# A change to a kernel

A Trainium2 kernel in raw Bass. Each change is traced through the code before it is run; then its result is given, and at the end why.

## The inputs

From the reference program:

~~~python
D_MODEL = 1024
BATCH = 1
SEQ = 1024
DEPTH = 2
N_A = max(1, DEPTH // 2)
N_B = DEPTH - N_A
D_CONV = D_MODEL
CONV_K = 3
N_HEADS = 16
HEAD_DIM = D_MODEL // N_HEADS
D_ATTN = N_HEADS * HEAD_DIM
Q_BLOCK = 128
EPS = 1e-6
DEPTH_2 = 1
HEAD_DIM_2 = 64
SWA_HEADS = 8
SWA_KV_HEADS = 2
SWA_GROUP = SWA_HEADS // SWA_KV_HEADS
WINDOW = 128
DIFF_HEADS = 4
DIFF_VDIM = 2 * HEAD_DIM_2
BLOCK = 128
D_FF = 2816
CONV_WIDTH = 3
RMS_EPS = 1e-6
NEG_INF = -1e30
SWA_Q = SWA_HEADS * HEAD_DIM_2
SWA_KV = SWA_KV_HEADS * HEAD_DIM_2
DIFF_QK = DIFF_HEADS * 2 * HEAD_DIM_2
DIFF_V = DIFF_HEADS * DIFF_VDIM
IN_COLS = SWA_Q + 2 * SWA_KV + 2 * DIFF_QK + DIFF_V + 2 * D_MODEL
_drawn_inputs = setup_inputs
def setup_inputs(seed=0):
    out = dict(first_inputs(seed))
    for name, value in second_inputs(seed + 1).items():
        if name != "x":
            out[name + "_2"] = value
    return out
def setup_inputs(seed=0):
    import zlib
    import numpy as np
    out = dict(_drawn_inputs(seed))
    spreads = {}
    factors = {'a_mod_b': 3.803,
     'a_norm_g': 3.612,
     'kv_mod_b': 8.0,
     'kv_norm_g': 8.0,
     'b_mod_b': 8.0,
     'b_norm_g': 8.0,
     'final_norm_g': 2.803,
     'norm1_g_2': 8.0,
     'swa_sinks_2': 200.0,
     'diff_subln_g_2': 45.981,
     'norm2_g_2': 8.0,
     'conv_b_2': 25.121,
     'final_g_2': 22.742}
    for name, (base, spread) in spreads.items():
        noise = np.random.default_rng([zlib.crc32(name.encode()), seed]).standard_normal(out[name].shape)
        drawn = base * np.exp(spread * noise) if base else spread * noise
        out[name] = __import__('jax').numpy.asarray(drawn.astype(out[name].dtype))
    for name, factor in factors.items():
        out[name] = (out[name] * factor).astype(out[name].dtype)
    return out
~~~

## The kernel

This version passes the check below. Parts that the changes do not touch are left out, as marked.

~~~python
from contextlib import ExitStack
import numpy as np
import concourse.bass as bass
from concourse import mybir
F32 = mybir.dt.float32
F32R = mybir.dt.float32r
ALU = mybir.AluOpType
ACT = mybir.ActivationFunctionType
AX_X = mybir.AxisListType.X
P = 128
T = 1024
D = 1024
KC = D // P
HALF = T // 2
NQ = HALF // P
NT = T // P
DH = 64
HEADS = 16
# ... lines 19 to 33 left out
MODS = [("a_mod_w", 0, 0), ("a_mod_w", 1, 0), ("a_mod_w", 2, 0), ("kv_mod_w", 0, 0), ("kv_mod_w", 1, 0),
# ... lines 35 to 94 left out
QK = 4
P1, P2, P6, P5, P7, P4, P3 = range(7)
TURN_LAG, VALUE_LAG, ROWS_LAG, BACK_LAG, OUT_LAG = 4, 7, 8, 9, 10
# ... lines 98 to 117 left out
def stick_item(n):
    return n // NT, STICK_ORDER[n % NT]
def stick_pieces():
    return [(n, p) for n in range(HEADS * NT) for p in range(stick_item(n)[1] // NQ + 1)]
STICK_ITEMS = HEADS * NT
STICK_PIECES = stick_pieces()
def head_done(e):
    return e // NT if 0 <= e < STICK_ITEMS and e % NT == NT - 1 else None
# ... lines 126 to 131 left out
def stick_turns():
    turns = []
    for t in range(STICK_ITEMS + OUT_LAG + 2):
        n = t - TURN_LAG
        if 0 <= n < STICK_ITEMS:
            turns += [("a", n, p) for p in range(stick_item(n)[1] // NQ + 1)]
# ... lines 138 to 140 left out
STICK_TURNS = stick_turns()
STICK_PLACE = {turn: c for c, turn in enumerate(STICK_TURNS)}
SWA_STEPS = 2 * SWA_HEADS
# ... lines 144 to 148 left out
PAIRS, PROBS = 3, 3
# ... lines 150 to 199 left out
        before = [used[b] for b in takes if used[b] is not None]
# ... lines 201 to 207 left out
def program(nc, a, out, known):
    names = {}
    ctx = ExitStack()
    with ctx:
# ... lines 212 to 214 left out
        KIB = 1024
        AT_X, AT_A, AT_B = base, base + 32 * KIB, base + 96 * KIB
        AT_W = base + 160 * KIB
        AT_M = AT_W + 24 * KIB
        AT_C = AT_M + 20 * KIB
        def at(name, offset, shape, dt=F32):
            return nc.alloc_sbuf_tensor_at(name, [P] + shape, dt, offset=offset)
# ... lines 222 to 251 left out
        a_T = [[at("a_T0", AT_M + 18 * KIB, [2, 2 * P])], [at("a_T1", AT_M, [4, 2 * P])],
# ... lines 253 to 279 left out
        PS = ctx.enter_context(nc.psum_tensor("PS", [P, 8, HALF], F32))
# ... lines 281 to 384 left out
        pe_done, act_done, dve_done, pool_done = sem("pe_done"), sem("act_done"), sem("dve_done"), sem("pool_done")
# ... lines 386 to 412 left out
        def step(s, *name, by=1):
            total[id(s)] = now(s) + by
            if name:
                names[name] = now(s)
        def at(*name):
            return known.get(name, 0)
# ... lines 419 to 437 left out
        EPS_COL, SILU_C, GS, SINK, LAM = 0, 1, 17, 25, 33
# ... lines 439 to 452 left out
        def second_loads(sp):
# ... lines 454 to 464 left out
                elif q < 3:
                    sp.wait_ge(pe_done, at("sec_S", 4 * q + 7, 0))
                else:
                    former, fm = diff_map(q - 3)
                    sp.wait_ge(pe_done, at("sec_S", SWA_STEPS + NT * former + NT - 1, fm))
                rows = slice((1 + j) * P + m * DH, (1 + j) * P + m * DH + DH)
                for hf in range(2):
                    dup(slot, hf, rows, ("k_in", "diff", q, hf), slice(hf * HALF, (hf + 1) * HALF))
            def swa_keys_values(g):
                if g:
                    sp.wait_ge(pe_done, at("seven", U_IN2, LAST_IN2, P3))
                dup(g, 0, slice(g * DH, (g + 1) * DH), ("k_in", "swa", g), slice(0, T))
                for e in range(2):
                    dst = vals[2 * g + e][:].rearrange("p (b s d) -> p b s d", b=NT, s=2)[:, :, e, :]
                    src = va_dram.rearrange("p (b s d) -> p b s d", b=NT, s=2)[:, :, g, :]
                    sp.dma_start(dst, src).then_inc(v_in[g], 16)
                    step(v_in[g], "v_in", "swa", g, by=16)
            def diff_value(j):
                x = 8 * j + 7
                sp.wait_ge(pe_done, at("sec_pv", x, second_pieces(x) - 1))
                sp.dma_start(vals[2 * (j % 2)][:], vd_dram[j]).then_inc(v_in[j % 2], 16)
                step(v_in[j % 2], "v_in", "diff", j, by=16)
            def queries(c):
                for e in range(2):
                    for part in range(2):
                        sp.dma_start(opA[part * DH:(part + 1) * DH, e, c, :].bitcast(F32),
                                     q2_dram[part, c * P + e * DH:c * P + (e + 1) * DH, :]).then_inc(q_in[c], 16)
                        step(q_in[c], "q_in", c, by=16)
            def query_half(c, e, hf):
                t = slice(hf * HALF, (hf + 1) * HALF)
                for part in range(2):
                    sp.dma_start(opA[part * DH:(part + 1) * DH, e, c, t].bitcast(F32),
                                 q2_dram[part, c * P + e * DH:c * P + (e + 1) * DH, t]).then_inc(q_half[c][hf], 16)
                    step(q_half[c][hf], "q_half", c, hf, by=16)
            def branch_weights(n):
                u = U_BRANCH + n
                for w, col0, row0, chunks, k0 in source(u):
                    src = w[row0:row0 + chunks * P, col0:col0 + P].rearrange("(k p) n -> p k n", p=P)
                    sp.dma_start(branch_raw(n)[:, k0:k0 + chunks, :], src).then_inc(w_in[u % 2], 16)
                    step(w_in[u % 2], "w_in", u, by=16)
            sp.wait_ge(in2_stored[0], at("in2_stored", U_IN2 + 16))
            sp.wait_ge(in2_stored[1], at("in2_stored", U_IN2 + 17))
            sp.wait_ge(pe_done, at("seven", U_IN2, LAST_IN2, P1))
            for c in range(4):
                for e in range(2):
                    query_half(c, e, 0)
            sp.wait_ge(pe_done, at("seven", U_IN2, LAST_IN2, P7))
            sp.wait_ge(dve_done, at("seven_w", U_IN2, LAST_IN2, P3))
            query_half(0, 0, 1)
            swa_keys_values(0)
            sp.wait_ge(pe_done, at("seven", U_IN2, LAST_IN2, P4))
            query_half(0, 1, 1)
            for c in range(1, 4):
                for e in range(2):
                    query_half(c, e, 1)
            sp.wait_ge(pe_done, at("seven", U_IN2, LAST_IN2, P3))
            swa_keys_values(1)
            for j in range(DIFF_HEADS):
                queries(4 + j)
            diff_keys(1)
            diff_keys(0)
            diff_value(0)
            diff_keys(2)
            for row in range(2):
                sp.wait_ge(in2_stored[row], at("in2_stored", in2_unit(LAST_IN2, row)))
            for n in range(2):
                branch_weights(n)
            for n in EARLY_GATES:
                sp.dma_start(gates[:, n, :], gate_dram[n]).then_inc(gates_in, 16)
                step(gates_in, "gates_in", by=16)
            for j in range(1, DIFF_HEADS):
                diff_value(j)
                diff_keys(2 * j + 1)
                if j < DIFF_HEADS - 1:
                    diff_keys(2 * j + 2)
        def turn_v(pe, u):
            pe.wait_ge(act_done, at("vt", u))
            if u not in FIRST_V:
                pe.wait_ge(act_done, at("v_hi", u - 1))
            for kb in range(NT):
# ... lines 545 to 550 stand in the diff
            first = STICK_BANK[n % NT] * HALF
            return PS[:].rearrange("p b t -> p (b t)")[:, first:first + (stick_item(n)[1] + 1) * P]
        def stick_z_former(n):
            return n - STICK_BANK_BACK[n % NT]
        def stick_pe(pe):
            def scores(n):
                h, i = stick_item(n)
                s = h % 2
                if n % NT == 0:
                    pe.wait_ge(head_in[h % 2], at("head_in", h))
                if n == 0:
                    pe.wait_ge(pool_done, at("stick_consts"))
                if stick_z_former(n) >= 0:
                    pe.wait_ge(dve_done, at("stick_scan", stick_z_former(n)))
                for k0 in range(0, (i + 1) * P, HALF):
                    width = min(HALF, (i + 1) * P - k0)
                    z = stick_z(n)[:, k0:k0 + width]
                    k = hin[:, s, 0, k0:k0 + width]
                    last = k0 + width == (i + 1) * P
                    pe.matmul(z, hin[:, s, 1, i * P:(i + 1) * P], k, start=True, stop=False)
                    ins = pe.matmul(z, hin[:, s, 2, i * P:(i + 1) * P], k, start=False, stop=True)
                    if last:
                        ins = pe.matmul(z[:, width - P:width], ident_r[:], mask_r[:], start=False, stop=True,
                                        skip_group_check=True)
                ins.then_inc(pe_done, 1)
                step(pe_done, "stick_s", n)
            def turn_free(c):
# ... lines 578 to 584 stand in the diff
                    c = STICK_PLACE["a", n, p]
                    turn_free(c)
                    for kb in stick_kbs(n, p):
                        ins = pe.transpose(PS[:, 4 + c % 2, (kb - NQ * p) * P:(kb - NQ * p + 1) * P],
                                           beta[n % BETAS][:, kb * P:(kb + 1) * P], ident[:])
                    ins.then_inc(pe_done, 1)
                    step(pe_done, "stick_T", n, p)
            def values(n):
                h, i = stick_item(n)
# ... lines 594 to 600 stand in the diff
                    ins = pe.matmul(PS[:, 6 + s, i * DH:(i + 1) * DH],
                                    a_T[i // 2][kb // NQ][:, kb % NQ, n % 2 * P:n % 2 * P + P],
                                    pair_v[j % 2][:, kb, s, :], start=(kb == 0), stop=(kb == i), skip_group_check=True)
                ins.then_inc(pe_done, 1)
                step(pe_done, "stick_v", n)
            def turn_back(j, hf):
                c = STICK_PLACE["o", j, hf]
                turn_free(c)
                pe.wait_ge(dve_done, at("stick_rows", 2 * j + 1))
                for b in range(NQ):
                    ins = pe.transpose(PS[:, 4 + c % 2, b * P:(b + 1) * P],
                                       rows_o[:, NQ * hf + b, :, :].rearrange("p s d -> p (s d)"), ident[:])
                ins.then_inc(pe_done, 1)
                step(pe_done, "stick_back", j, hf)
            pe.wait_ge(reader(U_BOUT - 1), at("free", U_BOUT - 1))
            pe.wait_ge(reader(U_BOUT - 2), at("free", U_BOUT - 2))
            pe.wait_ge(act_done, at("v_hi", U_QZ - 1))
            for n in range(STICK_ITEMS + OUT_LAG + 2):
                if n < STICK_ITEMS:
                    scores(n)
                if 0 <= n - VALUE_LAG < STICK_ITEMS:
                    values(n - VALUE_LAG)
                if 0 <= n - TURN_LAG < STICK_ITEMS:
                    turn(n - TURN_LAG)
                if pair_done(n, BACK_LAG):
                    turn_back(*pair_done(n, BACK_LAG))
        def piece_width(x, p):
            return HALF if x < SWA_STEPS else (min(NQ * p + NQ, diff_item(x)[1] + 1) - NQ * p) * P
        def turn_bank(c):
            return 4 + c % 2
        def copy_slot(x, p):
            return aT[:, COPY_PLACE[x, p] % 4, 0:piece_width(x, p)]
        def second_pe(pe):
            def swa_scores(x):
                n, hf = divmod(x, 2)
                if x % 4 < 2:
                    pe.wait_ge(q_half[n // 2][hf], at("q_half", n // 2, hf))
                if x % 8 == 0:
                    pe.wait_ge(k_in[n // 4][0], at("k_in", "swa", n // 4))
                if x >= 2:
                    pe.wait_ge(dve_done, at("sec_p", x - 2, 0))
                for b in range(NQ):
                    i = NQ * hf + b
                    pieces = [(0, (i - 1) * P, 2 * P)] if i else [(0, 0, P), (P, 0, P)]
                    for at0, k0, width in pieces:
                        dst = PS[:, 2 * (x % 2) + b // 2, (b % 2) * 2 * P + at0:(b % 2) * 2 * P + at0 + width]
                        for part in range(2):
                            ins = pe.matmul(dst, opA[:, n % 2, n // 2, i * P:(i + 1) * P],
                                            keys[n // 4][part][:, k0:k0 + width], start=(part == 0), stop=(part == 1))
                ins.then_inc(pe_done, 1)
                step(pe_done, "sec_S", x, 0)
            def diff_scores(x, m):
                j, i = diff_item(x)
                q = 2 * j + 1 - m
                if m and (x - SWA_STEPS) % NT == 0:
                    pe.wait_ge(q_in[(4 + j)], at("q_in", 4 + j))
                if (x - SWA_STEPS) % NT in (0, NQ):
                    pe.wait_ge(k_in[key_slot(q)][(x - SWA_STEPS) % NT // NQ], at("k_in", "diff", q, (x - SWA_STEPS) % NT // NQ))
                if DIFF_FORMER[x] is not None:
                    pe.wait_ge(dve_done, at("sec_p", DIFF_FORMER[x], m))
                else:
                    pe.wait_ge(dve_done, at("sec_p", SWA_STEPS - 1, 0))
                for k0 in range(0, (i + 1) * P, HALF):
                    width = min(HALF, (i + 1) * P - k0)
                    for part in range(2):
                        ins = pe.matmul(PS[:, 2 * m + DIFF_BANK[x] + k0 // HALF, 0:width],
                                        opA[:, m, 4 + j, i * P:(i + 1) * P],
                                        keys[key_slot(q)][part][:, k0:k0 + width], start=(part == 0), stop=(part == 1))
                ins.then_inc(pe_done, 1)
                step(pe_done, "sec_S", x, m)
            def turn_free(c):
                if c >= 2 and TURNS[c - 2][0] is None:
                    pe.wait_ge(act_done, at("sec_ln", TURNS[c - 2][1]))
                elif c >= 2:
                    pe.wait_ge(act_done, at("sec_aT", *TURNS[c - 2]))
            def turn(x):
                pe.wait_ge(dve_done, at("sec_n", x))
                for p in range(second_pieces(x)):
                    c = PLACE[x, p]
                    src = prob[x % PROBS] if x < SWA_STEPS else pair[(x - SWA_STEPS) % PAIRS][0]
                    turn_free(c)
                    for kb in range(piece_width(x, p) // P):
                        ins = pe.transpose(PS[:, turn_bank(c), kb * P:(kb + 1) * P],
                                           src[:, (NQ * p + kb) * P:(NQ * p + kb + 1) * P], ident[:])
# ... lines 685 to 706 left out
            def diff_values(x):
                j, i = diff_item(x)
                h = 2 * j + i // NQ
                if (x - SWA_STEPS) % NT == 0:
                    pe.wait_ge(v_in[j % 2], at("v_in", "diff", j))
                if x == items_of(h)[0]:
                    if j:
                        pe.wait_ge(dve_done, at("sec_o", h - 2))
                    else:
                        pe.wait_ge(dve_done, at("swa_out", 3, h % 2))
                for p in range(second_pieces(x)):
                    pe.wait_ge(act_done, at("sec_aT", x, p))
                    for c in range(piece_width(x, p) // P):
                        kb = NQ * p + c
                        ins = pe.matmul(PS[:, 6 + i // NQ, (i % NQ) * P:(i % NQ + 1) * P],
                                        vals[2 * (j % 2)][:, kb * P:(kb + 1) * P],
                                        copy_slot(x, p)[:, c * P:(c + 1) * P], start=(kb == 0), stop=(kb == i),
                                        skip_group_check=True)
                    ins.then_inc(pe_done, 1)
                    step(pe_done, "sec_pv", x, p)
            def values(t):
                x, h = valued_at(t), half_at(t, RMS_LAG)
                if x is not None and x < SWA_STEPS:
                    swa_values(x)
                elif x is not None:
                    diff_values(x)
                if h is not None:
                    rms(h)
            def rms(h):
                c = PLACE[None, h]
                turn_free(c)
                pe.wait_ge(pool_done, at("sec_sq_eps", h))
                pe.matmul(PS[:, turn_bank(c), :], ones[:], half_tile(h)[:, 0, :], start=True, stop=True).then_inc(pe_done, 1)
                step(pe_done, "sec_ss", h)
            def branch_swa(n, hf):
                pe.wait_ge(pool_done, at("split", U_BRANCH + n))
                if (n, hf) == (0, 0):
                    pe.wait_ge(dve_done, at("swa_out", 3, 1))
                    pe.wait_ge(dve_done, at("sec_p", STEPS - 1, 0))
                for k in range(4):
                    for m, (w, part) in enumerate(((0, 0), (1, 0), (0, 1))):
                        pe.matmul(PS[:, 2 * n + hf, :], branch_part(n, w)[:, k, :], opA[:, part, k, hf * HALF:(hf + 1) * HALF],
                                  start=(k == 0 and m == 0), stop=(k == 3 and m == 2))
            for t in range(SECOND_STEPS):
                x = turned_at(t)
                if x == 0:
                    pe.wait_ge(dve_done, at("block", U_IN2, LAST_IN2, 0, 1))
                if t == STEPS:
                    branch_swa(0, 0)
                if t == STEPS + DIFF_VALUE:
                    branch_swa(0, 1)
                if t < SWA_STEPS:
                    swa_scores(t)
                elif t < STEPS:
                    diff_scores(t, 1)
                    if (t - SWA_STEPS) % NT:
                        diff_scores(t, 0)
                if values_first(t):
                    values(t)
                if x is not None:
                    turn(x)
                if SWA_STEPS <= t < STEPS and (t - SWA_STEPS) % NT == 0:
                    diff_scores(t, 0)
                if not values_first(t):
                    values(t)
            for hf in range(2):
                branch_swa(1, hf)
        def stick_act(act):
            for n in range(STICK_ITEMS + OUT_LAG + 2):
                if n < STICK_ITEMS:
                    w = (stick_item(n)[1] + 1) * P
                    z = stick_z(n)
                    act.wait_ge(pe_done, at("stick_s", n))
                    if n == 0:
                        act.wait_ge(x_out, at("x_out", 0))
                    if n >= BETAS:
                        act.wait_ge(pe_done, at("stick_T", n - BETAS, stick_item(n - BETAS)[1] // NQ))
                    act.activation(beta[n % BETAS][:, 0:w], z, ACT.Sigmoid).then_inc(act_done, 1)
                    step(act_done, "stick_beta", n)
                    act.activation(z, z, ACT.Sigmoid, scale=-1.0).then_inc(act_done, 1)
# ... lines 787 to 802 stand in the diff
                n, hf = divmod(x, 2)
                act.wait_ge(dve_done, at("sec_p", x, 0))
                for b in range(NQ):
                    c = x % 4 * 4 + b
                    p = prob[x % PROBS][:, b * 2 * P:(b + 1) * 2 * P]
                    act.activation(p, p, ACT.Exp, bias=small[:, MX + c:MX + c + 1], scale=-2.0 ** -(n + 1),
                                   accum_out=small[:, RS + c:RS + c + 1]).then_inc(act_done, 1)
                    step(act_done, "sec_e", x, 0)
                c = x % 4 * 4
                act.activation(small[:, RI + c:RI + c + 4], small[:, MX + c:MX + c + 4],
                               ACT.Exp, bias=small[:, SINK + n:SINK + n + 1]).then_inc(act_done, 1)
                step(act_done, "sec_e", x, 0)
            def rows_exp(x):
                w = (diff_item(x)[1] + 1) * P
                if x - 4 >= SWA_STEPS:
                    act.wait_ge(pool_done, at("sec_gd", x - 4))
                for m in (1, 0):
                    c = x % 4 * 4 + m
                    p = pair[(x - SWA_STEPS) % PAIRS][m][:, 0:w]
                    act.wait_ge(dve_done, at("sec_p", x, m))
                    act.activation(p, p, ACT.Exp, bias=small[:, MX + c:MX + c + 1], scale=-1.0,
                                   accum_out=small[:, RS + c:RS + c + 1]).then_inc(act_done, 1)
                    step(act_done, "sec_e", x, m)
            def copies(x):
                for p in range(second_pieces(x)):
                    c = PLACE[x, p]
                    n = COPY_PLACE[x, p]
                    if n >= 4:
                        act.wait_ge(pe_done, at("sec_pv", *COPIES[n - 4]))
                    act.wait_ge(pe_done, at("sec_T", c))
                    act.activation(copy_slot(x, p), PS[:, turn_bank(c), 0:piece_width(x, p)], ACT.Copy).then_inc(act_done, 1)
                    step(act_done, "sec_aT", x, p)
            def swa_high(x):
                n, hf = divmod(x, 2)
                j = n // 2
                act.wait_ge(pe_done, at("sec_pv", x, 1))
                act.activation(opA[:, 0, j, hf * HALF:(hf + 1) * HALF], PS[:, 6 + hf, :], ACT.Copy).then_inc(act_done, 1)
                step(act_done, "swa_hi", j, hf)
            def square(h):
                x = items_of(h)[-1]
                act.wait_ge(pe_done, at("sec_pv", x, second_pieces(x) - 1))
                if h == LAST_HALF:
                    act.wait_ge(dve_done, at("sec_n", STEPS - PAIRS))
                elif h:
                    act.wait_ge(dve_done, at("sec_o", h - 1))
                act.activation(half_tile(h)[:, 0, :], PS[:, 6 + h % 2, :], ACT.Square).then_inc(act_done, 1)
                step(act_done, "sec_sq", h)
            def factor(h):
                act.wait_ge(pe_done, at("sec_ss", h))
                r = half_tile(h)[:, 0, :]
                act.activation(r, PS[:, turn_bank(PLACE[None, h]), :], ACT.Ln, scale=1.0 / P).then_inc(act_done, 1)
                step(act_done, "sec_ln", h)
                act.wait_ge(act_done, at("sec_ln", h))
                act.activation(r, r, ACT.Exp, scale=-0.5).then_inc(act_done, 1)
                step(act_done, "sec_rr", h)
            def diff_high(h):
                j, hf = divmod(h, 2)
                act.wait_ge(dve_done, at("sec_o", h))
                act.activation(opA[:, 0, 4 + j, hf * HALF:(hf + 1) * HALF], half_tile(h)[:, 1, :], ACT.Copy).then_inc(act_done, 1)
                step(act_done, "sec_ohi", h)
            for t in range(SECOND_STEPS):
                x = turned_at(t)
                if values_first(t) and t < STEPS:
                    rows_exp(t)
                if half_at(t, RMS_LAG) is not None:
                    factor(half_at(t, RMS_LAG))
                if x is not None:
                    copies(x)
                if t < SWA_STEPS:
                    exps(t)
                elif not values_first(t):
                    rows_exp(t)
                y = valued_at(t - 1)
                if y is not None and y < SWA_STEPS and y % 4 >= 2:
                    swa_high(y)
                if squared_at(t) is not None:
                    square(squared_at(t))
# ... lines 880 to 885 stand in the diff
                if j:
                    dve.wait_ge(pool_done, at("stick_out", j - 1, 0))
                dve.wait_ge(dve_done, now(dve_done))
                dve.tensor_copy(rows_o[:, :, s, :], PS[:, 6 + s, :].rearrange("p (b d) -> p b d", d=DH)).then_inc(dve_done, 1)
                step(dve_done, "stick_rows", h)
            def finish(j, hf):
                dve.wait_ge(pe_done, at("stick_back", j, hf))
                dve.wait_ge(reader(U_BOUT - 1), at("free", U_BOUT - 1))
                dve.wait_ge(dve_done, now(dve_done))
                dve.tensor_tensor(s_o[:, hf, :], PS[:, 4 + STICK_PLACE["o", j, hf] % 2, :], sz[:, j, hf * HALF:(hf + 1) * HALF],
                                  ALU.mult).then_inc(dve_done, 1)
                step(dve_done, "stick_o", j, hf)
            for n in range(STICK_ITEMS + OUT_LAG + 2):
                if n < STICK_ITEMS:
                    w = (stick_item(n)[1] + 1) * P
                    dve.wait_ge(act_done, at("stick_rest", n))
                    if n >= FACTORS:
                        dve.wait_ge(pool_done, at("stick_a", n - FACTORS))
                    dve.tensor_tensor_scan(rest[n % FACTORS][:, 0:w][:, ::-1], stick_z(n)[:, ::-1],
                                           beta[n % BETAS][:, 0:w][:, ::-1], 1.0, ALU.mult,
                                           ALU.bypass).then_inc(dve_done, 1)
                    step(dve_done, "stick_scan", n)
                if head_done(n - ROWS_LAG) is not None:
# ... lines 909 to 914 stand in the diff
                m = small[:, MX + x % 4 * 4:MX + x % 4 * 4 + 4]
                dve.wait_ge(pe_done, at("sec_S", x, 0))
                dve.wait_ge(pool_done, at("bias_s"))
                if x >= PROBS:
                    dve.wait_ge(pe_done, at("sec_T", last_piece(x - PROBS)))
                else:
                    dve.wait_ge(pool_done, at("seven_sum", U_IN2, LAST_IN2, P3))
                    for row in range(2):
                        dve.wait_ge(act_done, at("in2_used", in2_unit(LAST_IN2, row)))
                for b in range(NQ):
                    k = slice(b * 2 * P, (b + 1) * 2 * P)
                    dve.tensor_tensor_reduce(out=prob[x % PROBS][:, k], in0=bias[:, hf, k],
                                             in1=banks(2 * (x % 2))[:, k], scale=1.0,
                                             scalar=-MASKED * 1e3, op0=ALU.add, op1=ALU.min,
                                             accum_out=m[:, b:b + 1]).then_inc(dve_done, 1)
                    step(dve_done)
                dve.wait_ge(dve_done, now(dve_done))
                dve.tensor_scalar(m, m, 2.0 ** -(n + 1), small[:, NSINK + n:NSINK + n + 1], ALU.mult, ALU.min).then_inc(dve_done, 1)
                step(dve_done, "sec_p", x, 0)
            def diff_probs(x):
                j, i = diff_item(x)
                w = (i + 1) * P
                if (x - SWA_STEPS) % NT == 0:
                    dve.wait_ge(pool_done, at("bias_d"))
                    dve.wait_ge(dve_done, now(dve_done))
                    dve.tensor_scalar(bias[:, 0, :], bias[:, 0, :], 0.25, None, ALU.mult).then_inc(dve_done, 1)
                    step(dve_done)
                for m in (1, 0):
                    bank = 2 * m + DIFF_BANK[x]
                    c = MX + x % 4 * 4 + m
                    d = x - SWA_STEPS
                    dve.wait_ge(pe_done, at("sec_S", x, m))
                    if d >= PAIRS:
                        dve.wait_ge(pe_done, at("sec_T", last_piece(x - PAIRS)))
                    elif d == 0:
                        dve.wait_ge(pe_done, at("sec_pv", SWA_STEPS // 2 - 1, 1))
                    else:
                        dve.wait_ge(pe_done, at("sec_T", last_piece(SWA_STEPS - 1)))
                        if d == 2:
                            dve.wait_ge(pe_done, at("sec_pv", SWA_STEPS - 1, 1))
                    dve.wait_ge(dve_done, now(dve_done))
                    dve.tensor_tensor_reduce(out=pair[(x - SWA_STEPS) % PAIRS][m][:, 0:w], in0=bias[:, 0, T - w:],
                                             in1=PS[:].rearrange("p b t -> p (b t)")[:, bank * HALF:bank * HALF + w],
                                             scale=1.0, scalar=-MASKED * 1e3, op0=ALU.add, op1=ALU.min,
                                             accum_out=small[:, c:c + 1]).then_inc(dve_done, 1)
                    step(dve_done, "sec_p", x, m)
            def swa_norm(x):
                c = x % 4 * 4
                r = small[:, RI + c:RI + c + 4]
                dve.wait_ge(act_done, at("sec_e", x, 0))
                dve.wait_ge(dve_done, now(dve_done))
                dve.tensor_tensor(r, r, small[:, RS + c:RS + c + 4], ALU.add).then_inc(dve_done, 1)
                step(dve_done)
                dve.wait_ge(dve_done, now(dve_done))
                dve.reciprocal(r, r).then_inc(dve_done, 1)
                step(dve_done)
                dve.wait_ge(dve_done, now(dve_done))
                for b in range(NQ):
                    p = prob[x % PROBS][:, b * 2 * P:(b + 1) * 2 * P]
                    dve.tensor_scalar(p, p, r[:, b:b + 1], None, ALU.mult).then_inc(dve_done, 1)
                    step(dve_done, "sec_n", x)
            def combine(x):
                c, w = x % 4 * 4, (diff_item(x)[1] + 1) * P
                r, f = small[:, RI + c + 1:RI + c + 2], small[:, RI + c:RI + c + 1]
                p0, p1 = (pair[(x - SWA_STEPS) % PAIRS][m][:, 0:w] for m in range(2))
                dve.wait_ge(act_done, at("sec_e", x, 0))
                dve.wait_ge(dve_done, now(dve_done))
                dve.reciprocal(r, small[:, RS + c + 1:RS + c + 2]).then_inc(dve_done, 1)
                step(dve_done)
                dve.wait_ge(dve_done, now(dve_done))
                dve.scalar_tensor_tensor(out=f, in0=r, scalar=small[:, LAMS:LAMS + 1], in1=small[:, RS + c:RS + c + 1],
                                         op0=ALU.mult, op1=ALU.mult).then_inc(dve_done, 1)
                step(dve_done)
                dve.wait_ge(dve_done, now(dve_done))
                dve.scalar_tensor_tensor(out=p0, in0=p1, scalar=f, in1=p0, op0=ALU.mult, op1=ALU.add).then_inc(dve_done, 1)
                step(dve_done, "sec_n", x)
            def swa_low(x):
                n, hf = divmod(x, 2)
                j, t = n // 2, slice(hf * HALF, (hf + 1) * HALF)
                dve.wait_ge(act_done, at("swa_hi", j, hf))
# ... lines 995 to 1022 left out
        def _(sp):
# ... lines 1024 to 1064 left out
            def weights(u):
                if not (u < 2 or u - 2 in NO_UNIT):
                    sp.wait_ge(split_by(u - 2), at("split", u - 2))
                for n, (w, col0, row0, chunks, k0) in enumerate(source(u)):
                    src = w[row0:row0 + chunks * P, col0:col0 + P].rearrange("(k p) n -> p k n", p=P)
                    sp.dma_start(w_raw[:, u % 2, k0:k0 + chunks, :], src).then_inc(w_in[u % 2], 16)
# ... lines 1071 to 1075 left out
            def reload(n):
                sp.wait_ge(x_out, at("x_out", n))
                if n == 0:
                    sp.wait_ge(pe_done, at("stick_v", STICK_ITEMS - 1))
# ... lines 1080 to 1084 left out
            def head_loads(h):
# ... lines 1086 to 1104 left out
                if h % 2 == 0:
                    j = h // 2
                    if j >= 2:
                        sp.wait_ge(pe_done, at("stick_v", 2 * NT * (j - 1) - 1))
# ... lines 1109 to 1134 left out
            def seven_load(q, i):
# ... lines 1136 to 1143 left out
                for row in range(2):
                    src = seven_columns(q, i, row)
                    sp.dma_start((w_raw, w_odd)[i % 2][:, row], src.rearrange("(k p) n -> p k n", p=P)).then_inc(seven_in[i % 2], 16)
# ... lines 1147 to 1165 left out
            def row_gains():
                sp.wait_ge(pe_done, at("unit", down_unit(0, 1, KC - 1), 0))
                for e in range(2):
                    src = a["final_g_2"][e * HALF:(e + 1) * HALF].rearrange("(o d) -> o d", o=1)
                    sp.dma_start(g_rows[:, e, HALF:T], src.to_broadcast([P, HALF])).then_inc(g_in, 16)
# ... lines 1171 to 1245 left out
        def _(pool):
# ... lines 1247 to 1305 left out
            def stick_pool():
# ... lines 1307 to 1318 left out
                for n in range(STICK_ITEMS + OUT_LAG + 2):
                    if n < STICK_ITEMS:
                        w = (stick_item(n)[1] + 1) * P
# ... lines 1322 to 1698 left out
        def _(act):
# ... lines 1700 to 1719 left out
            def act_v(u, x):
# ... lines 1721 to 1729 left out
                act.activation(vt[:], banks(bank(u, 0)), ACT.Copy).then_inc(act_done, 1)
                step(act_done, "vt", u)
                names[("free", u)] = names[("vt", u)]
            def act_v_hi(u, x):
# ... lines 1734 to 1737 left out
                act.activation(vplain[:, u % 2, 0, :], banks(4), ACT.Copy).then_inc(act_done, 1)
                step(act_done, "v_hi", u)
            def store_v(u, x, dst):
                act.wait_ge(act_done, at("v_hi", u))
                act.dma_start(dst, vplain[:, u % 2, 0, :]).then_inc(v_stored[u % 2], 16)
                step(v_stored[u % 2], "v_stored", u, by=16)
            def act_part(n, x, shift):
# ... lines 1745 to 1752 left out
                act.activation(opA[:, 0, j, hf * HALF:(hf + 1) * HALF], hn_of(n, x), ACT.Copy).then_inc(act_done, 1)
                step(act_done, "hi", n, x)
            def act_split(u):
# ... lines 1756 to 1764 left out
                act.activation(hi, raw, ACT.Copy).then_inc(act_done, 1)
# ... lines 1766 to 1785 left out
            def act_parts(n, shift):
# ... lines 1787 to 1802 left out
                act.activation(w_hi[:, u % 2], w_raw[:, u % 2], ACT.Copy).then_inc(act_done, 1)
# ... lines 1804 to 1827 left out
            for j in range(KC):
                for hf in range(2):
# ... lines 1830 to 1832 left out
                    act.activation(X[:, j, hf * HALF:(hf + 1) * HALF], PS[:, n % 4, :], ACT.Copy).then_inc(act_done, 1)
# ... lines 1834 to 1842 left out
            for j in range(KC):
                u = U_AIN + 4 * j
                for hf in range(2):
# ... lines 1846 to 1851 left out
                    act.activation(cs[:, hf, :], PS[:, 2 * (u % 2) + hf, :], ACT.Copy).then_inc(act_done, 1)
# ... lines 1853 to 1861 left out
                for hf in range(2):
                    act.wait_ge(dve_done, at("yz", j, hf))
                    act.wait_ge(act_done, now(act_done))
                    act.activation(opB[:, 0, j, hf * HALF:(hf + 1) * HALF], yt[:, hf, :], ACT.Copy).then_inc(act_done, 1)
                    step(act_done, "yh", j, hf)
            act_half_stage("kv", U_KV, KV_SHIFT, ("kv",))
            def weight_high(q, i, which):
# ... lines 1869 to 1885 left out
                act.activation(seven_weight(q, i, which, 0), seven_source(i, which), ACT.Copy).then_inc(act_done, 1)
                step(act_done, "seven_hi", q, i, which)
            def token_high(q, which, c):
# ... lines 1889 to 1892 left out
                act.activation(token_part(which, 0, c), token_sum(which, c), ACT.Copy).then_inc(act_done, 1)
                step(act_done, "token_hi", q, which, c)
            def snap(q, i, n):
# ... lines 1896 to 1909 left out
                act.activation(block_tile(q, i, 1)[:, 0:HALF] if n == 2 else M[1][:, n * HALF:(n + 1) * HALF],
                               PS[:, seven_bank(i, P1), :], ACT.Copy).then_inc(act_done, 1)
                step(act_done, "snap", q, i, n)
            def in2_copy(i, row):
# ... lines 1914 to 1917 left out
                act.activation(block_tile(U_IN2, i, row)[:], banks(bank(u, 0)), ACT.Copy).then_inc(act_done, 1)
                step(act_done, "in2_copy", u)
            def in2_use(i, row):
# ... lines 1921 to 1930 left out
                if kind == "value":
                    act.wait_ge(pe_done, at("v_T", u))
                    first = seven_bank(i, P1) + 2 * row
                    act.activation(in2_plain(row), PS[:, first:first + 2, :], ACT.Copy).then_inc(act_done, 1)
# ... lines 1935 to 1938 left out
                else:
                    act.activation(in2_stage(row, 0), halves_of(tile[:]), ACT.Copy, scale=in2_scale(in2_place(u))).then_inc(act_done, 1)
                    step(act_done, "in2_used", u)
            def in2_store(i, row):
# ... lines 1943 to 1951 left out
                elif in2_kind(u) == "value":
                    dst = va_dram if n == 13 else vd_dram[n - 14]
                    act.dma_start(halves_of(dst), in2_plain(row)).then_inc(in2_stored[row], 16)
# ... lines 1955 to 2023 left out
            def act_hl(u, former, scale):
# ... lines 2025 to 2028 left out
                act.activation(stage[:, u % 2, 0, :], banks(bank(u, 0)), ACT.Copy, scale=scale).then_inc(act_done, 1)
# ... lines 2030 to 2062 left out
            for n in range(KC):
                for hf in range(2):
                    act.wait_ge(dve_done, at("mz", n, hf))
                    act.wait_ge(act_done, now(act_done))
                    act.activation(opB[:, 0, n, hf * HALF:(hf + 1) * HALF], d_o[:, hf, :], ACT.Copy).then_inc(act_done, 1)
                    step(act_done, "mh", n, hf)
            act_half_stage("n2", U_FFN, SHIFT2, ("n2",))
            def first_copies(f, u):
                for hf in range(2):
# ... lines 2072 to 2074 left out
                    act.activation(M[0][:, hf * HALF:(hf + 1) * HALF], PS[:, bank(u, hf), :], ACT.Copy).then_inc(act_done, 1)
# ... lines 2076 to 2082 left out
            def z_high(f, hf):
# ... lines 2084 to 2089 left out
                act.activation(z_part(f, 0, hf), yt[:, hf, :], ACT.Copy).then_inc(act_done, 1)
                step(act_done, "fh", f, hf)
            def z_store(f):
                act.wait_ge(dve_done, at("fl", f, 1))
                act.wait_ge(act_done, at("fh", f, 1))
                for part in range(2):
                    src = opB[:, part, QK + 2 * (f % 2):QK + 2 * (f % 2) + 2, 0:HALF].bitcast(F32)
                    act.dma_start(z_dram[f, part].rearrange("p (h t) -> p h t", h=2), src).then_inc(z_stored[f % 2], 16)
# ... lines 2098 to 2197 left out
        def _(dve):
            def mod_steps(pieces):
                for n in pieces:
# ... lines 2201 to 2203 left out
                    src = SILU_C + 8 * MODS[g][2] + kc
                    c = small[:, src:src + 1]
# ... lines 2206 to 2347 left out
            def first_steps(g, ks):
                for kc in ks:
                    src = SILU_C + 8 * MODS[g][2] + kc
                    c = small[:, src:src + 1]
# ... lines 2352 to 2402 left out
            def conv(src, w, j, kc, hf, bias_col, name):
# ... lines 2404 to 2407 left out
                if b is None:
                    dve.wait_ge(dve_done, now(dve_done))
                    dve.tensor_scalar(o, src[:, t0:t0 + HALF], w_of(2), None, ALU.mult).then_inc(dve_done, 1)
                    step(dve_done)
                else:
                    dve.wait_ge(dve_done, now(dve_done))
                    dve.tensor_scalar(o, src[:, t0:t0 + HALF], w_of(2), b, ALU.mult, ALU.add).then_inc(dve_done, 1)
                    step(dve_done)
                for tap, back in ((1, 1), (0, 2)):
                    lo = max(0, back - t0)
                    dve.wait_ge(dve_done, now(dve_done))
                    dve.scalar_tensor_tensor(out=o[:, lo:], in0=src[:, t0 + lo - back:t0 + HALF - back],
# ... lines 2420 to 2759 left out
~~~

## The check

Each version is built for the chip and then run in the instruction-level simulator with its race detector on. The run must end, and the outputs must be finite and agree with the reference within bounds. A version can fail by a data race, a semaphore race, a deadlock, NaN or inf, wrong values, a read of memory that it has not written, or a refusal by the build. The simulator fills memory that was never written with NaN and refuses most reads of bytes that still belong to an earlier tile.

## Change 1, to the kernel above

~~~diff
--- before.py
+++ after.py
@@ -545,6 +545,8 @@
                 ins = pe.transpose(PS[:, 4 + kb // 4, (kb % 4) * P:(kb % 4 + 1) * P], vt[:, kb * P:(kb + 1) * P], ident[:])
             ins.then_inc(pe_done, 1)
             step(pe_done, "v_T", u)
+        def copied_by(p):
+            return dve_done if p else act_done
         def stick_kbs(n, p):
             return range(NQ * p, min(NQ * p + NQ, stick_item(n)[1] + 1))
         def stick_z(n):
@@ -578,7 +580,7 @@
                 if c >= 2 and STICK_TURNS[c - 2][0] == "o":
                     pe.wait_ge(dve_done, at("stick_o", *STICK_TURNS[c - 2][1:]))
                 elif c >= 2:
-                    pe.wait_ge(act_done, at("stick_hi", *STICK_TURNS[c - 2][1:]))
+                    pe.wait_ge(copied_by(STICK_TURNS[c - 2][2]), at("stick_hi", *STICK_TURNS[c - 2][1:]))
             def turn(n):
                 pe.wait_ge(pool_done, at("stick_a", n))
                 for p in range(stick_item(n)[1] // NQ + 1):
@@ -594,7 +596,8 @@
                 j, s = divmod(h, 2)
                 if n % (2 * NT) == 0:
                     pe.wait_ge(value_in[j % 2], at("value_in", j))
-                pe.wait_ge(act_done, at("stick_hi", n, i // NQ))
+                for p in range(i // NQ + 1):
+                    pe.wait_ge(copied_by(p), at("stick_hi", n, p))
                 if h >= 2 and n % NT == 0:
                     pe.wait_ge(dve_done, at("stick_rows", h - 2))
                 for kb in range(i + 1):
@@ -787,16 +790,15 @@
                     step(act_done, "stick_rest", n)
                 m = n - TURN_LAG
                 if 0 <= m < STICK_ITEMS:
-                    for p in range(stick_item(m)[1] // NQ + 1):
-                        c = STICK_PLACE["a", m, p]
-                        kbs = stick_kbs(m, p)
-                        act.wait_ge(pe_done, at("stick_T", m, p))
-                        if m >= NT:
-                            act.wait_ge(pe_done, at("stick_v", m - NT))
-                        dst = a_T[stick_item(m)[1] // 2][p][:, 0:len(kbs), m % 2 * P:m % 2 * P + P]
-                        src = PS[:, 4 + c % 2, 0:len(kbs) * P].rearrange("p (k q) -> p k q", q=P)
-                        act.activation(dst, src, ACT.Copy).then_inc(act_done, 1)
-                        step(act_done, "stick_hi", m, p)
+                    c = STICK_PLACE["a", m, 0]
+                    kbs = stick_kbs(m, 0)
+                    act.wait_ge(pe_done, at("stick_T", m, 0))
+                    if m >= NT:
+                        act.wait_ge(pe_done, at("stick_v", m - NT))
+                    dst = a_T[stick_item(m)[1] // 2][0][:, 0:len(kbs), m % 2 * P:m % 2 * P + P]
+                    src = PS[:, 4 + c % 2, 0:len(kbs) * P].rearrange("p (k q) -> p k q", q=P)
+                    act.activation(dst, src, ACT.Copy).then_inc(act_done, 1)
+                    step(act_done, "stick_hi", m, 0)
         def second_act(act):
             act.preload_act_table_set("natural_log_exp_and_others")
             def exps(x):
@@ -880,6 +882,16 @@
                 if half_at(t, RMS_LAG + 1) is not None:
                     diff_high(half_at(t, RMS_LAG + 1))
         def stick_dve(dve):
+            def second_copy(m):
+                c = STICK_PLACE["a", m, 1]
+                kbs = stick_kbs(m, 1)
+                dve.wait_ge(pe_done, at("stick_T", m, 1))
+                if m >= NT:
+                    dve.wait_ge(pe_done, at("stick_v", m - NT))
+                dst = a_T[stick_item(m)[1] // 2][1][:, 0:len(kbs), m % 2 * P:m % 2 * P + P]
+                src = PS[:, 4 + c % 2, 0:len(kbs) * P].rearrange("p (k q) -> p k q", q=P)
+                dve.tensor_copy(dst, src).then_inc(dve_done, 1)
+                step(dve_done, "stick_hi", m, 1)
             def rows_out(h):
                 j, s = divmod(h, 2)
                 dve.wait_ge(pe_done, at("stick_v", NT * h + NT - 1))
@@ -909,6 +921,9 @@
                     rows_out(head_done(n - ROWS_LAG))
                 if pair_done(n, OUT_LAG):
                     finish(*pair_done(n, OUT_LAG))
+                m = n - TURN_LAG
+                if 0 <= m < STICK_ITEMS and stick_item(m)[1] >= NQ:
+                    second_copy(m)
         def second_dve(dve):
             def swa_probs(x):
                 n, hf = divmod(x, 2)
~~~

### Trace

1. Hunks in order.
   - Hunk 1 adds `copied_by(p)`: `dve_done` for p=1, `act_done` for p=0.
   - Hunk 2: PE's `turn_free` chooses that semaphore for turn c-2 (banks 4 and 5).
   - Hunk 3: PE's `values` waits once per piece instead of once on the last piece.
   - Hunk 4: ACT copies piece 0 only, into `a_T[i // 2][0]`.
   - Hunk 5 adds DVE `second_copy(m)`: PSUM bank 4 + c%2 to `a_T[i // 2][1]`, increment on `dve_done`, name `("stick_hi", m, 1)`.
   - Hunk 6 calls it at the end of DVE iteration n, with m = n - 4, when i >= 4.

2. Names and bodies. `copied_by` is nested in `program` before its callers, and both semaphores are assigned earlier. `step(act_done, "stick_hi", m, 0)` and `step(dve_done, "stick_hi", m, 1)` use distinct keys, so neither overwrites the other in `names`. Pieces number `i // NQ + 1` with NQ = 4, so i = 0..3 gives piece 0 alone, and i = 4..7 gives two. The guard `stick_item(m)[1] >= NQ` matches that exactly. For i = 5, `stick_kbs(m, 1)` is range(4, 6), `len` is 2, dst is [P, 2, 128] and src is 256 columns viewed as [P, 2, 128]. For i = 7 it is 4 blocks, 512 columns, one whole bank. Shapes agree, and no piece is missed or copied twice.

3. Is the operand pair legal? DVE reads one PSUM tensor (`PS` is F32) and writes SBUF. The Trainium skill's PSUM page lets VectorE read PSUM. The printed `a_T` declarations use `at`, whose default is F32; the later entries are cut off. An F32 copy changes no value compared with the Copy activation. The narrow-write rule concerns writes into PSUM and does not apply here.

4. Can PE overwrite bank 4 + c%2 under a reader? Tuples are `("a", n, p)` or `("o", j, hf)`. For "a", index [2] is p, so p=0 gives `act_done` and p=1 gives `dve_done`, each compared with a value recorded on that same semaphore. The "o" case is taken first with `dve_done` and `stick_o`. Take a middle run of two-piece items: a(m,0)=c, a(m,1)=c+1, a(m+1,0)=c+2. Turn c+2 waits on ACT for (m,0), and turn c+3 waits on DVE for (m,1). Every bank is handed over copier by copier. With single-piece items, c+1 may be a(m+1,0), and the selector still reads the p of that very tuple. ACT and DVE may read at once only turns c and c+1, which lie in different banks. The access closes on `pe.wait_ge(copied_by(STICK_TURNS[c - 2][2]), ...)`.

5. Does `values` see both pieces? The old wait on the last piece covered piece 0 through ACT's order. The new loop for i = 6 waits on `act_done` for (n,0) and on `dve_done` for (n,1), and for i = 2 on `act_done` for (n,0). The matmul reads `a_T[i // 2][kb // NQ]` with kb // NQ in {0, 1}. The read-after-write is ordered for both halves.

6. Write-after-read on `a_T[..][1]`. Item m and item m-8 have the same i (`STICK_ORDER[n % NT]`) and the same m%2, so they share a slot. DVE has its own `dve.wait_ge(pe_done, at("stick_v", m - NT))`; it was not left behind with ACT. For m < 8 there is no former item, and the question becomes who used the AT_M bytes before. Formerly ACT made this copy, behind its own wait on `stick_T(m,1)`. Now DVE waits `stick_T(m,1)`; PE reached that after `stick_a(m)` from Pool. The printed Pool loop is cut, but `stick_a(m)` is computed from the scan of m, since DVE reuses `rest` only after it. The scan waits `stick_rest(m)` on ACT, behind all earlier ACT work and behind ACT's `x_out` wait. In addition PE itself waits `v_hi` of `U_QZ - 1` before any score. So the earlier ACT history reaches DVE through the chain, subject to the unprinted Pool lines.

7. Deadlock? DVE iteration n is: scan(n), perhaps `rows_out`, perhaps `finish`, then copy(n-4,1), which waits for PE's turn(n-4) in PE iteration n.
   - First trips: n = 0..3 have no copy. At n = 4, m = 0; PE needs scores(4), whose former item is below 4 (its scan is already issued), and `stick_a(0)`.
   - Middle n = 40: PE iteration 40 does scores(40), needing an earlier scan; values(33), whose copy DVE did in iteration 37; then turn(36), whose c-2 belongs to an earlier item or an "o".
   - Does scan(n+1) now wait on something new? It already needed rest(n+1), which followed ACT's copy of (n-4,1), which needed `stick_T(n-4,1)`. The edge existed through ACT, so no new cycle comes from scans.

8. The sharper case is an "o" turn. `turn_back` runs in PE iteration k, after turn(k-4); `finish` for it runs in DVE iteration k+1 (lags 9 and 10). In PE iteration k+1, piece 1 of turn(k-3) can have that "o" as c-2, so `stick_T(k-3,1)` needs `stick_o`. If `second_copy` stood before `finish` in DVE iteration k+1, DVE would wait for itself. The call stands after `finish(*pair_done(n, OUT_LAG))`, so `stick_o` comes first. `finish` in turn needs `stick_back`, whose c-2 is a(k-4,0) on ACT iteration k or, for the last pair, a(k-10,0) on ACT iteration k-6. Both precede it. The exact places of "o" turns are in omitted lines, but PE's calling order fixes them.

9. `rows_out` before the copy: it waits `stick_v` of item n-8, done in PE iteration n-1, needing the copy from ACT iteration n-4. It also waits Pool's `stick_out(j - 1, 0)`, a pair whose finish is about 16 items back. Neither depends on copy(n-4,1). At the tail, m = 127 is copied at n = 131; the range reaches 139, and values(127) runs at 134. Nothing is dropped.

10. After the phase: could later users of banks 4 and 5 or of AT_M miss DVE's copies? Every copy precedes a `stick_v`, which later reuse of `a_T` must outwait anyway. The turns before the last two are all waited for by PE in `turn_free`, and the final turns are "o" turns, unchanged.

11. Same-engine accesses on DVE: the scan writes `rest`, `rows_out` writes `rows_o`, `finish` writes `s_o`, and the copy touches none of them; its own former copy into the slot lies behind the `stick_v` wait, so no DVE self-wait is owed for these. Increments on `dve_done` are by DVE alone, and `now(dve_done)` waits shift with the count.

12. Weighing: no fault was found. The residual risk is an omitted line that waits `act_done` on a `("stick_hi", m, 1)` name, or an unprinted user of the `a_T` bytes. The riskiest new access is DVE's read of bank 4 + c%2 and its write of `a_T[..][1]`; it is closed by the `copied_by` waits in `turn_free` and `values`, with the call placed after `finish` preventing the cycle. The forecast is a pass.

Verdict before the run: it passes the check (chance of passing: 89 in 100).

### Result

The version passed the check. It also gave the right result on a Trainium2 chip.

## Why change 1 passed

A near version deadlocked:

~~~text
DeadlockException: Deadlock detected!
simulate(): machine quiescent with 9 timeline(s) still parked — deadlock:
  Core 0: PE waits for DVE, DVE waits for PE.
  Core 0: PE is stuck at I-8237 (Matmult, kernel.py:590): dve_done (Sem102) is 563 and must be >= 565. DVE I-24996 (TensorCopy, kernel.py:893) would add 1, but comes 1 instruction after I-24995, where DVE is stuck; 1487 more instructions would add to it.
  Core 0: DVE is stuck at I-24995 (EventSemaphore, just before kernel.py:893): pe_done (Sem100) is 267 and must be >= 268. PE I-8238 (Matmult, kernel.py:590) would add 1, but comes 1 instruction after I-8237, where PE is stuck; 1022 more instructions would add to it.
[cut]
~~~

From that version to this one:

~~~diff
--- before.py
+++ after.py
@@ -918,11 +918,11 @@
                                            ALU.bypass).then_inc(dve_done, 1)
                     step(dve_done, "stick_scan", n)
-                m = n - TURN_LAG
-                if 0 <= m < STICK_ITEMS and stick_item(m)[1] >= NQ:
-                    second_copy(m)
                 if head_done(n - ROWS_LAG) is not None:
                     rows_out(head_done(n - ROWS_LAG))
                 if pair_done(n, OUT_LAG):
                     finish(*pair_done(n, OUT_LAG))
+                m = n - TURN_LAG
+                if 0 <= m < STICK_ITEMS and stick_item(m)[1] >= NQ:
+                    second_copy(m)
         def second_dve(dve):
             def swa_probs(x):
~~~

The easiest break is DVE's order inside one iteration. PE runs `turn_back` in iteration k, and in iteration k+1 piece 1 of `turn(k-3)` takes the turn two places later. Its `turn_free` therefore waits `dve_done` for `stick_o`, which `finish` increments in DVE iteration k+1. `second_copy(k-3)` in that same DVE iteration waits `stick_T` of that very piece. Placing the call after `finish(*pair_done(n, OUT_LAG))` puts the increment first.

The near version placed it before. Its message fits: `dve_done` is 563 and PE needs 565. The parked `TensorCopy` would make 564, and the increment after it, likely the `finish` multiply, 565. DVE is parked before that copy because `pe_done` is 267 and it needs 268, which PE's I-8238 behind the stuck I-8237 would give. The message names no turn, so its being an "o" turn is likely, not shown; the moved lines are the only difference.

The rule comes from the code: an in-order queue must not wait for a result that needs its own later increment. The data side is kept by `pe.wait_ge(copied_by(p), at("stick_hi", n, p))`, by the same selector in `turn_free`, and by DVE's own `stick_v` wait. The chip run of this version was also right; the near version on a chip is not run.

The trace in hindsight. Step 8 decided it, and predicted the near version's cycle before the message was shown. Step 9 has a false phrase: "a pair whose finish is about 16 items back". The pair's last item is 16 back at the even head's `rows_out`; its `finish`, at `OUT_LAG` 10, is likely about 6 iterations back (`pair_done` is left out). The order still holds. Step 6 rested on unseen Pool lines and guessed that piece 1 lies in AT_M: the printed `a_T0` and `a_T1` entries do not show where it lies. Step 10's later reuse also rested on left-out lines. The pass settles the doubt about a stale `act_done` lookup and earlier users of those bytes for the simulator; the right chip result agrees.

To carry over. When a PSUM evacuation moves to another engine's in-order queue, follow the producer's bank-free wait two turns back: if it needs an increment from that same queue, the increment must be issued before the moved copy.
